# A change to a kernel

A Trainium2 kernel in Tile. Each change is traced through the code before it is run; then its result is given, and at the end why.

## The inputs

From the reference program:

~~~python
D_MODEL = 1024
BATCH = 1
SEQ = 256
DEPTH = 2
GRID_W = 64
CTX_LEN = 256
N_Q_HEADS = 8
N_KV_HEADS = 2
GQA_GROUP = N_Q_HEADS // N_KV_HEADS
HEAD_DIM = 64
ATTN_W = N_Q_HEADS * HEAD_DIM
KV_W = N_KV_HEADS * HEAD_DIM
ROPE_THETA = 10000.0
Q_BLOCK = 128
ATTN_SCALE = HEAD_DIM ** -0.5
CHUNK = 128
SG_GROUPS = 4
SG_GROUP_W = 128
SG_W = SG_GROUPS * SG_GROUP_W
FT_GROUPS = 4
FT_GROUP_W = 128
FT_W = FT_GROUPS * FT_GROUP_W
N_BRANCH = 3
BRANCH_W = 512
OFF_Q = 0
OFF_K = OFF_Q + ATTN_W
OFF_V = OFF_K + KV_W
OFF_U = OFF_V + KV_W
OFF_SGV = OFF_U + SG_W
OFF_FT = OFF_SGV + SG_W
OFF_GATE = OFF_FT + FT_W
IN_W = OFF_GATE + N_BRANCH * D_MODEL
D_FF = 2816
N_EXPERTS = 8
TOP_K = 2
D_FF_EXPERT = 3584
N_DENSE = (DEPTH + 1) // 2
N_MOE = DEPTH // 2
DEEPNORM_ALPHA = (2 * DEPTH) ** 0.25
DEEPNORM_BETA = (8 * DEPTH) ** -0.25
LN_EPS = 1e-6
RMS_EPS = 1e-6
kernel_name = "hybrid_gated_attn_sgmlp_fourier_moe_dit"
_drawn_inputs = setup_inputs
def setup_inputs(seed: int = 0) -> dict:
    key = jax.random.key(seed)
    ks = jax.random.split(key, 24)
    def nrm(k, shape, scale):
        return jax.random.normal(k, shape, jnp.float32) * scale
    d = D_MODEL
    col_scale = jnp.ones((IN_W,), jnp.float32).at[OFF_V:OFF_V + KV_W].set(DEEPNORM_BETA)
    return {
        'x': nrm(ks[0], (BATCH, SEQ, d), 1.0),
        'c': nrm(ks[1], (BATCH, d), 1.0),
        'ctx': nrm(ks[2], (BATCH, CTX_LEN, d), 1.0),
        'c_ctx': nrm(ks[3], (d,), 1.0),
        'w_mod': nrm(ks[4], (DEPTH, d, 6 * d), d ** -0.5),
        'b_mod': nrm(ks[5], (DEPTH, 6 * d), 0.02),
        'w_in': nrm(ks[6], (DEPTH, d, IN_W), d ** -0.5) * col_scale,
        'q_norm': 1.0 + nrm(ks[7], (DEPTH, HEAD_DIM), 0.02),
        'k_norm': 1.0 + nrm(ks[8], (DEPTH, HEAD_DIM), 0.02),
        'sg_w': nrm(ks[9], (DEPTH, SG_GROUPS, CHUNK, CHUNK), CHUNK ** -0.5),
        'sg_b': 1.0 + nrm(ks[10], (DEPTH, SG_GROUPS, CHUNK), 0.02),
        'w_branch': nrm(ks[11], (DEPTH, N_BRANCH, BRANCH_W, d), BRANCH_W ** -0.5),
        'w_out': nrm(ks[12], (DEPTH, d, d), d ** -0.5 * DEEPNORM_BETA),
        'ln1_g': 1.0 + nrm(ks[13], (DEPTH, d), 0.02),
        'ln1_b': nrm(ks[14], (DEPTH, d), 0.02),
        'ln2_g': 1.0 + nrm(ks[15], (DEPTH, d), 0.02),
        'ln2_b': nrm(ks[16], (DEPTH, d), 0.02),
        'ffn_w_gate': nrm(ks[17], (N_DENSE, d, D_FF), d ** -0.5),
        'ffn_w_up': nrm(ks[18], (N_DENSE, d, D_FF), d ** -0.5 * DEEPNORM_BETA),
        'ffn_w_down': nrm(ks[19], (N_DENSE, D_FF, d), D_FF ** -0.5 * DEEPNORM_BETA),
        'router': nrm(ks[20], (N_MOE, d, N_EXPERTS), d ** -0.5),
        'exp_w_gate': nrm(ks[21], (N_MOE, N_EXPERTS, d, D_FF_EXPERT), d ** -0.5),
        'exp_w_up': nrm(ks[22], (N_MOE, N_EXPERTS, d, D_FF_EXPERT), d ** -0.5 * DEEPNORM_BETA),
        'exp_w_down': nrm(ks[23], (N_MOE, N_EXPERTS, D_FF_EXPERT, d), D_FF_EXPERT ** -0.5 * DEEPNORM_BETA),
    }
def setup_inputs(seed=0):
    import zlib
    import numpy as np
    out = dict(_drawn_inputs(seed))
    spreads = {}
    factors = {'ctx': 8.0, 'b_mod': 3.443, 'q_norm': 38.826, 'k_norm': 38.886, 'sg_b': 24.69}
    for name, (base, spread) in spreads.items():
        noise = np.random.default_rng([zlib.crc32(name.encode()), seed]).standard_normal(out[name].shape)
        drawn = base * np.exp(spread * noise) if base else spread * noise
        out[name] = __import__('jax').numpy.asarray(drawn.astype(out[name].dtype))
    for name, factor in factors.items():
        out[name] = (out[name] * factor).astype(out[name].dtype)
    return out
~~~

## The kernel

This version passes the check below. Parts that the changes do not touch are left out, as marked.

~~~python
from collections import deque
from contextlib import ExitStack, contextmanager
from itertools import islice
import concourse.bass as bass
import concourse.tile as tile
from concourse import mybir
from concourse.bass import ds
F32 = mybir.dt.float32
F32R = mybir.dt.float32r
BF = mybir.dt.bfloat16
I32 = mybir.dt.int32
AF = mybir.ActivationFunctionType
OP = mybir.AluOpType
AX = mybir.AxisListType
D = 1024
T = 256
FF = 2816
FE = 3584
NE = 8
EPS = 1e-6
ALPHA = 4.0 ** 0.25
DEPTH = 2
# ... lines 23 to 29 stand in the diff
    'au0123456 bp ad0123456 bu0123456 cp bd0123456 cu0123456 dp cd0123456 du0123456 dd0123456',
)
U_FT, U_SGV, U_U, U_Q, U_KV, U_GATE = 0, 2, 4, 6, 8, 9
MOD_GROUPS = ((0, 2), (1, 3), (4, 5), (6, 8), (7, 9), (10, 11))
class Act:
    def __init__(self, hi=None, lo=None):
        self.h, self.l = hi or [], lo or []
    def parts(self, kt, b):
        i, j = divmod(kt, 4)
        s = slice(b * 128, (b + 1) * 128)
        return self.h[i][:, j, s], self.l[i][:, j, s] if self.l else None
class Joint:
    def __init__(self):
        self.h, self.l = [], []
    def parts(self, kt, b):
        i, j = divmod(kt, 2)
        s = slice(b * 128, (b + 1) * 128)
        return self.h[i][:, j, s], self.l[i][:, j, s]
class Pair:
    def __init__(self, kind):
        self.kind, self.flat, self.aT, self.sums, self.work, self.done = kind, {}, {}, None, {}, 0
        self.shared = self.py = None
        self.small = (False, kind == 'mixed')
class Mixed:
    def __init__(self, first, second):
        self.first, self.second = first, second
    def parts(self, kt, i):
        if i:
            return self.second[:, kt, :], None
        return self.first[:, 0, kt, :], self.first[:, 1, kt, :]
class Side:
    def __init__(self, gen):
        self.gen, self.done, self.result = gen, False, None
    def step(self):
        if not self.done:
            try:
                next(self.gen)
            except StopIteration as e:
                self.done, self.result = True, e.value
def ahead(gen, n):
    q = deque()
    for item in gen:
        q.append(item)
        if len(q) > n:
            yield q.popleft()
    yield from q
def mixer_units(l, s):
    inu = lambda u, n=512: [(('w_inu', l, u + i), n) for i in range(n // 256)]
    one = lambda u: [(('w_inu', l, u), 512)]
    P = one(U_FT) + one(U_SGV) + one(U_FT + 1) + one(U_SGV + 1) + inu(U_U) + inu(U_Q)
    if s == 'L':
        P += inu(U_KV, 256) * 2
    gate = lambda n, hh: inu(U_GATE + (n * 2 + hh) * 2)
    branch = lambda n, hh: [(('w_branchu', l, n, hh), 512)]
    for n in (2, 1):
        for hh in range(2):
            P += gate(n, hh) + branch(n, hh)
    P += gate(0, 0) + gate(0, 1) + branch(0, 0) + branch(0, 1)
    return P + [(('w_outu', l, u), 512) for u in range(4)]
def ffn_units():
    f = lambda a, b, n=512: [(('ffnu', u), n) for u in range(a, b)]
    up = lambda c: f(4 * c, 4 * c + 4) if c < 5 else f(20, 22, 256)
    last = up(5) + f(30, 33, 1024)
    return up(0) + up(0) + up(1) + f(22, 26) + up(2) + up(3) + f(26, 30) + up(4) + last + last
class Net:
    def __init__(self, ctx, tc, I, O):
        self.tc, self.nc, self.I, self.O = tc, tc.nc, I, O
        self.side, self.slow, self.ticks, self.slow_every = deque(), deque(), 0, 3
        self.rate, self.credit = 1.0, 0.0
        pool = lambda name, **k: ctx.enter_context(tc.tile_pool(name=name, **k))
        self.const = pool("const", bufs=1)
        self.t4p = pool("t4", bufs=18)
        self.t2p = pool("t2", bufs=7)
        self.u2p = pool("u2", bufs=4)
        self.smp = pool("sm", bufs=16)
        self.xp = pool("xp", bufs=4)
        self.psum = [tc.tile_pool(name=n, bufs=b, space=bass.MemoryType.PSUM)
                     for n, b in (("ps", 4), ("sd", 2), ("pt", 2))]
        self.ps, self.sd, self.pt = (p.__enter__() for p in self.psum)
        self.dram = pool("dr", bufs=1, space=bass.MemoryType.DRAM)
# ... lines 110 to 113 left out
    def kt4(self, shape, dt=F32):
        return self.mixc.tile(shape, dt, name="kt4", tag="kt4", bufs=2)
    def g4(self, shape, dt=F32):
        return self.g4p.tile(shape, dt, name="g4", tag="g4")
    def u2(self, shape, dt=F32):
        return self.u2p.tile(shape, dt, name="u2", tag="u2")
# ... lines 120 to 122 left out
        return self.ps.tile(list(shape), dt, name="mm", tag="mm")
# ... lines 124 to 126 left out
        return self.pt.tile(list(shape), dt, name="tr", tag="tr")
# ... lines 128 to 170 left out
    def mm3(self, out, a, w, first, last):
        (ah, al), (wh, wl) = a, w
        mm = self.nc.tensor.matmul
        mm(out, ah, wh, start=first, stop=False)
        mm(out, ah, wl, start=False, stop=False)
        mm(out, al, wh, start=False, stop=last)
# ... lines 177 to 186 left out
                    hi = self.hip.tile([128, a2, n], F32R, name="hi", tag="hi")
# ... lines 188 to 191 left out
        w, o, hi, lo = next(self.stream)
# ... lines 193 to 198 left out
    def linear(self, act, units, n, outs, k0=0, first=True, last=True):
        a = 2048 // n
        nk = a * len(units)
        for u, what in enumerate(units):
            for _ in range(2):
                o, hi, lo = self.half(what)
                for b, out in outs:
                    for j in range(hi.shape[1]):
                        kt = u * a + o + j
                        self.mm3(out, act.parts(k0 + kt, b), (hi[:, j, :], lo[:, j, :]),
                                 first and kt == 0, last and kt == nk - 1)
# ... lines 210 to 253 left out
        nc, I, c = self.nc, self.I, self.const
# ... lines 255 to 279 left out
        nc, I, c = self.nc, self.I, self.mixc
# ... lines 281 to 290 left out
        hi = c.tile([128, 2, 128], F32R, name="dch")
# ... lines 292 to 298 left out
    def layer_consts(self, l):
        nc, I, c = self.nc, self.I, self.mixc
# ... lines 301 to 304 left out
        self.sgb = c.tile([128, 4], F32, name="sgb", bufs=2)
        nc.sync.dma_start(self.sgb, I['sg_bT'][l])
        self.gn, self.tab = {}, {}
        for w in ('q', 'k'):
            g = c.tile([128, 64], F32, name=w + "g", bufs=2)
            nc.sync.dma_start(g, I[w + '_norm'][l].partition_broadcast(128))
            t = c.tile([128, 2, 2, 64], F32, name=w + "tab", bufs=2)
# ... lines 312 to 318 left out
    def g_mod(self, l, g, acc=None, load=None):
        nc, I = self.nc, self.I
# ... lines 321 to 344 left out
        mc = self.const.tile([128, 2, 2, 4], F32, name=f"mc{g}", bufs=2)
# ... lines 346 to 380 left out
    def g_modulate(self, act, tiles, l, s, which, t4=None, kind=None):
# ... lines 382 to 406 left out
        ps = [self.mmps((128, n)) for _ in range(2)]
# ... lines 408 to 434 left out
        ps = self.zcols(l, act, U_KV, 256)
# ... lines 436 to 466 left out
        ps = self.zcols(l, act, U_Q)
# ... lines 468 to 538 left out
        py = None
# ... lines 540 to 552 left out
    def g_sgv(self, gs):
# ... lines 554 to 556 left out
        for b in range(2):
            g = gs[b]
# ... lines 559 to 603 left out
    def g_fourier(self, fh, fl):
# ... lines 605 to 608 left out
        for g in range(0, 6, 2):
            if g < 4:
                p = self.sdps((128, 2, 256))
                for i in range(2):
                    gs = slice((g + i) * 128, (g + i + 1) * 128)
                    for b in range(2):
                        self.mm3(p[:, i, :], (fh[:, b, gs], fl[:, b, gs]), self.dl[b], b == 0, b == 1)
# ... lines 616 to 634 left out
        ps = self.zcols(l, act, U_GATE + (n * 2 + hh) * 2)
# ... lines 636 to 639 left out
    def out_kept(self, aT, ps, w, b, u):
        for o, hi, lo in (k[1:] for k in w if k[0] == u):
            for j in range(2):
                self.mm3(ps[b][u % 2], aT.parts(4 * (u // 2) + o + j, b), (hi[:, j, :], lo[:, j, :]),
# ... lines 644 to 658 left out
    def residual_half(self, x, hh, p, gate, alpha, sums=None):
# ... lines 660 to 662 left out
        nc.vector.tensor_mul(t, p, gate[:, s])
# ... lines 664 to 683 left out
    def mixer(self, l, s, act, kv_c=None, early=None):
        nc, I = self.nc, self.I
        self.rate = (1.9, 1.85, 1.95)[2 * l + (s == 'C')]
        zf, zv = ([self.mmps() for _ in range(2)] for _ in range(2))
        lin = lambda u, z, k: self.linear(act, [('w_inu', l, u + k)], 512, list(enumerate(z)), k0=4 * k,
                                          first=k == 0, last=k == 1)
# ... lines 690 to 704 left out
        gs = []
        for b in range(2):
            g = self.u2([128, 4, 128])
            nc.scalar.activation(g, zv[b].rearrange("p (g d) -> p g d", d=128), AF.Gelu_apprx_tanh)
            gs.append(g)
        sv = self.spawn(self.g_sgv(gs))
        ps = self.zcols(l, act, U_U)
# ... lines 712 to 742 left out
        ps = [[self.mmps() for _ in range(2)] for _ in range(2)]
# ... lines 744 to 749 left out
        for u in range(4):
            if u == 2:
                self.need(tr)
            self.linear(aT, [('w_outu', l, u)], 512, [(b, ps[b][u % 2]) for b in range(2)],
                        k0=4 * (u // 2), first=u < 2, last=u >= 2)
        return [self.finish(s, ps, rows)]
    def ffn(self, sL, sC):
        nc, I = self.nc, self.I
        acts, aT = {'L': self.need(sL)}, Joint()
        def up(c, ss):
# ... lines 760 to 766 left out
            gs = []
            for w in range(2):
# ... lines 769 to 785 left out
                for g, p in enumerate(z):
                    if w == 0:
                        a = self.u2([128, 2, 256])
                        nc.scalar.activation(a, p, AF.Silu)
                        gs.append(a)
                    else:
                        nc.vector.tensor_mul(gs[g], gs[g], p)
            t0 = 2 * (c % 2)
            for g, a in enumerate(gs):
# ... lines 795 to 800 left out
        def down(p):
            for hh in range(2):
                ps = [self.mmps() for _ in range(4)]
                for k in range(2):
                    self.linear(aT, [('ffnu', 22 + 4 * p + 2 * hh + k)], 512, list(enumerate(ps)), k0=4 * k,
                                first=k == 0, last=k == 1)
                for i, s in enumerate('LC'):
                    for b in range(2):
                        self.residual_half(self.x[s][b], hh, ps[2 * i + b], rows[s], ALPHA if p == 0 else 1.0)
            aT.h.clear()
            aT.l.clear()
# ... lines 812 to 818 left out
        down(0)
        up(2, 'LC')
        up(3, 'LC')
        down(1)
# ... lines 823 to 825 left out
        def last(s):
# ... lines 827 to 831 left out
            for k in range(3):
                for _ in range(2):
                    o, hi, lo = self.half(('ffnu', 30 + k))
                    kt = 2 * k + o
                    for b in range(2):
                        for hh in range(2):
                            c = slice(hh * 512, (hh + 1) * 512)
                            self.mm3(ps[b][hh], aT.parts(kt, b + 2 * (s == 'C')), (hi[:, 0, c], lo[:, 0, c]),
# ... lines 840 to 842 left out
        return last
    def moe_consts(self):
        nc, I, c = self.nc, self.I, self.moec
# ... lines 846 to 851 left out
        self.iota = {'whole': it[:, 0:3:2], 'mixed': it[:, 0:2], 'tiny': it[:, 3:5]}
# ... lines 853 to 857 left out
        self.before = ld('before', [128, 2, 8, 8])
# ... lines 859 to 862 left out
    def last_out(self, aT, rows, ps, w):
# ... lines 864 to 909 left out
        last = turn(0, xn0)
        with self.tc.issue_after(last.ins):
# ... lines 912 to 934 left out
        mm = nc.tensor.matmul
# ... lines 936 to 961 left out
        valid = self.sm([128, 6, 2])
        V.tensor_reduce(valid.rearrange("p a b -> p (a b)"), a, op=OP.add, axis=AX.X)
        ld = self.sm([128, 6])
        V.tensor_tensor(ld, ef[:, :, 0], ef[:, :, 1], op=OP.not_equal)
        self.ldb = c.tile([128, 6], I32, name="ldb")
        V.tensor_mul(self.ldb, ld, valid[:, :, 1])
        few, k = self.sm([128, 2, 8]), self.sm([128, 2])
        for i, most in ((0, 64.5), (1, 32.5)):
            V.scalar_tensor_tensor(few[:, i, :], p[:, 16:24], most, a[:, 2 * STATIC_PAIRS - 3 + i, :],
                                   op0=OP.is_gt, op1=OP.mult)
        V.tensor_reduce(k[:, 0:1], few.rearrange("p a b -> p (a b)"), op=OP.add, axis=AX.X)
        self.kind = c.tile([128, 1], I32, name="kind")
        V.scalar_tensor_tensor(self.kind, ld[:, 0:1], 2.0, k[:, 0:1], op0=OP.mult, op1=OP.add)
        gid = self.t2([128, 2, 8])
        V.scalar_tensor_tensor(gid, ib[:, None, :].to_broadcast([128, 2, 8]), 128.0,
                               p[:, 0:16].rearrange("p (b e) -> p b e", b=2), op0=OP.mult, op1=OP.add)
        for k in range(2):
            t = self.t2([128, 2, 8])
            V.scalar_tensor_tensor(t, rank, float(k), gid, op0=OP.is_equal, op1=OP.mult)
            V.tensor_reduce(self.gms[:, 0, k, :], t, op=OP.add, axis=AX.X)
        return L, rank, valid
    def choices(self, L, rank, valid, j0):
        nc, c = self.nc, self.moec
        V = nc.vector
        np_ = self.sm([128, 1])
        V.tensor_reduce(np_, valid[:, :, 0], op=OP.add, axis=AX.X)
        V.tensor_scalar_max(self.npairs, np_, float(STATIC_PAIRS))
        ms = self.sm([128, 2, 2])
        for k in range(2):
            t = self.sm([128, 2, 8])
            V.scalar_tensor_tensor(t, rank, float(k), L, op0=OP.is_equal, op1=OP.mult)
            V.tensor_reduce(ms[:, k, :], t, op=OP.add, axis=AX.X)
        d = self.sm([128, 2])
        V.tensor_sub(d, ms[:, 1, :], ms[:, 0, :])
        ex = self.sm([128, 2])
        nc.scalar.activation(ex, d, AF.Exp)
        V.tensor_scalar_add(d, ex, 1.0)
        V.reciprocal(self.gate[:, 0, :], d)
        V.tensor_mul(self.gate[:, 1, :], ex, self.gate[:, 0, :])
        for j in set(range(1, STATIC_PAIRS + 1)) - {j0}:
            V.tensor_scalar_add(self.gms[:, j], self.gms[:, 0], -256.0 * j)
    def long(self, shape, dt):
        if self.nlong == self.longs:
            return self.t4(shape, dt)
        self.nlong += 1
        return self.longp.tile(shape, dt, name="long", tag="long", bufs=self.longs)
    def g_pair_prep(self, gm, t4=None, kind='whole'):
        nc = self.nc
        iota = self.iota[kind]
        G = []
        for b in range(2):
            t = self.t2([128, 2, 128])
            nc.vector.tensor_scalar(t, iota, gm[:, 0, b:b + 1], None, op0=OP.is_equal)
            g = self.gp.tile([128, 256], F32R, name="G", tag="G", bufs=4)
            nc.vector.scalar_tensor_tensor(g.rearrange("p (a t) -> p a t", a=2), iota, gm[:, 1, b:b + 1], t,
                                           op0=OP.is_equal, op1=OP.add)
            G.append(g)
        n = 128 if kind == 'tiny' else 256
        def gathered(kt2):
            p = self.trps([128, 2, n])
            for m in range(2):
                c = slice((2 * kt2 + m) * 128, (2 * kt2 + m + 1) * 128)
                for b in range(2):
                    for i in range(2):
                        nc.tensor.matmul(p[:, m, :], self.xs[b][i][:, c], G[b][:, :n], start=b + i == 0,
                                         stop=b + i == 2)
            return p
        if kind == 'tiny':
            act = self.t4([128, 8, 128])
            for kt2 in range(4):
                self.modulated(act[:, 2 * kt2:2 * kt2 + 2, :], gathered(kt2), 1, 'L', 1, kt2)
                yield
            return act, G
        act = Act()
        yield from self.g_modulate(act, gathered, 1, 'L', 1, t4, kind)
        return act, G
    def g_pair_gates(self, gm, G, tiny=False):
        nc = self.nc
        V = nc.vector
        p = self.trps([128, 2, 256], F32R)
        for i in range(2):
            for b in range(2):
                nc.tensor.transpose(p[:, i, b * 128:(b + 1) * 128], G[b][:, i * 128:(i + 1) * 128], self.identr)
        GT = self.gp.tile([128, 2, 256], F32R, name="GT", tag="GT")
        nc.scalar.activation(GT, p.bitcast(F32), AF.Copy)
        yield
        ge = [self.sm([128, 4]) for _ in range(3)]
        for i in range(3):
            V.tensor_scalar(ge[i], gm.rearrange("p k b -> p (k b)"), 128.0 * i, None, op0=OP.is_ge)
        gc = self.sm([128, 2, 2])
        for i in range(2):
            t = self.sm([128, 4])
            V.tensor_sub(t, ge[i], ge[i + 1])
            V.tensor_mul(t, t, self.gate.rearrange("p k b -> p (k b)"))
            V.tensor_add(gc[:, i, :], t[:, 0:2], t[:, 2:4])
        gs = self.gp.tile([128, 2, 2, 2], F32R, name="gs", tag="gs")
        V.tensor_copy(gs[:, :, :, 0], gc)
        V.tensor_sub(gs[:, :, :, 1], gc, gs[:, :, :, 0].bitcast(F32))
        p = self.trps([128, 2, 2])
        gate = self.gp.tile([128, 2], F32, name="gslot", tag="gslot")
        if tiny:
            for i in range(2):
                for h in range(2):
                    for b in range(2):
                        nc.tensor.matmul(p[:, i, :], G[b][:, h * 128:(h + 1) * 128], gs[:, i, b, :],
                                         start=h + b == 0, stop=h + b == 2)
            for i in range(2):
                s = slice(64 * i, 64 * i + 64)
                V.tensor_reduce(gate[s, 0:1], p[s, i, :], op=OP.add, axis=AX.X)
            yield
            return GT, gate
        for i in range(2):
            for b in range(2):
                nc.tensor.matmul(p[:, i, :], G[b][:, i * 128:(i + 1) * 128], gs[:, i, b, :], start=b == 0, stop=b == 1)
        V.tensor_reduce(gate, p, op=OP.add, axis=AX.X)
        yield
        return GT, gate
    def scatter(self, ys, GT, alpha, b, hh, sums=None):
        p = self.mmps()
        if 'tiny' in ys:
            for k in range(2):
                self.nc.tensor.matmul(p, GT[:, hh, b * 128:(b + 1) * 128], ys['tiny'][k], start=k == 0, stop=k == 1)
        else:
            for i in range(2):
                for k in range(2):
                    self.nc.tensor.matmul(p, GT[:, i, b * 128:(b + 1) * 128], ys[i, hh][k],
                                          start=i + k == 0, stop=i + k == 2)
        self.residual_half(self.x['L'][b], hh, p, self.m5, alpha, sums)
    def g_scatter(self, ys, GT, alpha):
        for hh in range(2):
            for b in range(2):
                self.scatter(ys, GT, alpha, b, hh)
                yield
    def g_final(self, ys, GT, alpha, g, beta):
        nc = self.nc
        sums = [self.sm([128, 2]) for _ in range(2)]
        for hh in range(2):
            for b in range(2):
                self.scatter(ys, GT, alpha, b, hh, sums[b])
            yield
        nm = [self.stats_by_sum(self.x['L'][b], sums[b]) for b in range(2)]
        for b in range(2):
            nmu, r = nm[b]
            y = self.t4([128, 1024])
            for hh in range(2):
                s = slice(hh * 512, (hh + 1) * 512)
                nc.vector.scalar_tensor_tensor(y[:, s], self.x['L'][b][:, s], nmu, g[:, s], op0=OP.add, op1=OP.mult)
            for hh in range(2):
                s = slice(hh * 512, (hh + 1) * 512)
                nc.vector.scalar_tensor_tensor(y[:, s], y[:, s], r, beta[:, s], op0=OP.mult, op1=OP.add)
                nc.sync.dma_start(self.O['out'][0, b * 128:(b + 1) * 128, s], y[:, s])
            yield
    def pair_regs(self, j):
        nc = self.nc
        jj = slice(j, j + 1) if isinstance(j, int) else ds(j, 1)
        ex = [nc.sync.value_load(self.ei[0:1, i, jj], min_val=0, max_val=NE - 1) for i in range(2)]
        return ex, {k: getattr(nc, k).value_load(self.ldb[0:1, jj], min_val=0, max_val=1)
                    for k in ('sync', 'scalar', 'vector')}
    def expert_halves(self, plan, one=None, tiny=()):
        nc = self.nc
        regs = {} if one is None else {0: ([one], None)}
        singles = deque(u for j, u in plan if j == 0) if one is not None else ()
        kept = {}
        def parts(u, rs, rv=None):
            n = 512 if u < 56 else 1024
            hi = self.hip.tile([128, 1024 // n, n], F32R, name="hi", tag="hi")
            lo = self.lop.tile([128, 1024 // n, n], F32R, name="lo", tag="lo")
            hf, lf = (a.rearrange("p a n -> p (a n)") for a in (hi, lo))
            nc.scalar.activation(hf, rs, AF.Copy)
            nc.vector.tensor_sub(lf, rs if rv is None else rv, hf.bitcast(F32))
            return hi, lo
        for j, u in plan:
            key = j if isinstance(j, int) else 'loop'
            if key not in regs:
                regs[key] = self.pair_regs(j)
            ex, ldb = regs[key]
            if one is not None and j == 0:
                if u not in kept:
                    raw = self.rawp.tile([128, 2, 1024], F32, name="rp", tag="rp")
                    us = [singles.popleft() for _ in range(min(2, len(singles)))]
                    assert us[0] == u
                    for i, v in enumerate(us):
                        nc.sync.dma_start(raw[:, i, :], self.I['expu'][ds(ex[0], 1), v].squeeze(0))
                    kept.update((v, raw[:, i, :]) for i, v in enumerate(us))
                hi, lo = parts(u, kept.pop(u))
# ... lines 1147 to 1149 left out
            raw = self.rawp.tile([128, 2, 1024], F32, name="rp", tag="rp")
            for i in range(2):
                nc.sync.dma_start(raw[:, i, :], self.I['expu'][ds(ex[i], 1), u].squeeze(0),
                                  **({'cond': ldb['sync']} if i and j not in tiny else {}))
            if j in tiny:
                yield from ((i, raw[:, i, :], None) for i in range(2))
                continue
            yield 0, *parts(u, raw[:, 0, :])
            yield 1, *parts(u, *(raw[:, ds(ldb[k], 1), :].squeeze(1) for k in ('scalar', 'vector')))
    def gate_up_one(self, P, c):
        nc = self.nc
        gs = []
        for w in range(2):
# ... lines 1163 to 1175 left out
            for g in range(2):
                if w == 0:
                    t = self.u2([128, 2, 256])
                    nc.scalar.activation(t, z[g], AF.Silu)
                    gs.append(t)
                else:
                    nc.vector.tensor_mul(gs[g], gs[g], z[g])
        P.aT[c] = act = Act()
        self.act_tiles(act)
        def split():
            for g in range(2):
                self.split(act.h[0][:, 2 * g:2 * g + 2, :], act.l[0][:, 2 * g:2 * g + 2, :], gs[g])
# ... lines 1188 to 1190 left out
    def gate_up(self, P, c):
        nc = self.nc
        zs = []
        for w in range(2):
            z = [self.mmps() for _ in range(2)]
            zs.append(z)
            for k in range(0, 8, 2):
                yield
                for i, hi, lo in islice(self.stream, 2):
                    for m in range(2):
                        self.mm3(z[i], P.act.parts(k + m, i), (hi[:, m, :], lo[:, m, :]), k + m == 0, k + m == 7)
                    self.tick()
            if w == 0:
                gs = []
                for i in range(2):
                    t = self.u2([128, 512])
                    nc.scalar.activation(t, z[i], AF.Silu)
                    gs.append(t)
        for i in range(2):
            nc.vector.tensor_mul(gs[i], gs[i], zs[1][i])
        P.flat[c] = self.spawn_first(self.g_turned(gs))
# ... lines 1212 to 1215 left out
    def mm_item(self, P, i, out, x, w, first, last):
        if P.small[i]:
            self.nc.tensor.matmul(out, x[0], w[0], start=first, stop=False)
            self.nc.tensor.matmul(out, x[0], w[1], start=False, stop=last)
        else:
            self.mm3(out, x, w, first, last)
# ... lines 1222 to 1225 left out
    def gate_up_mixed(self, P, c):
        nc = self.nc
        gs = []
        def item(z):
# ... lines 1230 to 1233 left out
            gs.append(t)
        def gate(z):
            yield from item(z)
            nc.scalar.activation(gs[0][0:64], gs[0][0:64], AF.Silu)
        def up(z, a, b):
# ... lines 1239 to 1243 left out
            nc.vector.tensor_mul(gs[0][0:64], gs[0][0:64], gs[1][0:64])
            yield
            p = self.trps([128, 4, 1, 64])
            for k in range(4):
                nc.tensor.transpose(p[:, k, 0, :], gs[0][0:64, k * 128:(k + 1) * 128], self.ident[0:64, 0:64])
            self.split_halves(b, p)
            return a, b
        for w in range(2):
            self.settle(P)
            z = [self.mmps() for _ in range(2)]
            for k in range(0, 8, 2):
                yield
                for i, hi, lo in islice(self.stream, 2):
                    for m in range(2):
                        kt = k + m
                        self.mm_item(P, i, z[i], P.act.parts(kt, i), (hi[:, m, :], lo[:, m, :]), kt == 0, kt == 7)
                    self.tick()
            if w == 0:
                g = self.u2([128, 512])
                nc.scalar.activation(g, z[0], AF.Silu)
                P.flat[c] = self.spawn_first(gate(z[1]))
# ... lines 1265 to 1301 left out
    def down_tiny(self, P, cs):
        if P.py is None:
            P.py = self.mmps()
        for c in cs:
            for k in range(4):
                yield
                if k == 0:
                    self.need(P.flat.pop(c))
                    t = P.aT.pop(c)[:, c % 4]
                h, q = divmod(k, 2)
                raws = [r for _, r, _ in islice(self.stream, 2)]
                for i in range(2):
                    x = t[:, q, 64 * i + 32 * h:64 * i + 32 * h + 32]
                    for hh in range(2):
                        o = 64 * i + 32 * hh
                        self.nc.tensor.matmul(P.py[o:o + 32, :], x, raws[i][:, hh * 512:(hh + 1) * 512],
                                              start=c + k == 0, stop=c + k == 9)
                self.tick()
                self.tick()
        return P.py
    def g_turned(self, gs):
        t = self.t4([128, 4, 256])
        for b in range(2):
            p = self.trps()
            for c in range(4):
                self.tr(p[:, c, :], gs[b][:, c * 128:(c + 1) * 128])
# ... lines 1328 to 1344 left out
    def down(self, P, cs, last=False):
        py = [[self.mmps() for _ in range(2)] for _ in range(2)]
        parts = {}
        def prepare(c):
            parts[c] = self.spawn_first(self.g_parts(P, c) if P.kind in ('whole', 'mixed') else
                                        self.after([P.flat.pop(c)]))
        prepare(cs[0])
        for n, c in enumerate(cs):
            for k in range(4):
                yield
                if k == 0:
                    self.need(parts[c])
                    if n + 1 < len(cs):
                        prepare(cs[n + 1])
                    act = P.aT.pop(c)
                split = last and c == cs[-1] and k >= 2
                if split and k == 3:
                    continue
                units = list(islice(self.stream, 4)) if split else islice(self.stream, 2)
                for hs in ((0,), (1,)) if split else ((0, 1),):
                    for m, (i, hi, lo) in enumerate(units):
                        kt = k + m // 2
                        for hh in hs:
                            s = slice(hh * 512, (hh + 1) * 512)
                            x, w = act.parts(kt, i), (hi[:, 0, s], lo[:, 0, s])
                            first, end = n == 0 and kt == 0, c == cs[-1] and kt == 3
                            self.mm_item(P, i, py[i][hh], x, w, first, end)
                        self.tick()
        return py
    def partial(self, P, py):
        nc = self.nc
        if P.kind == 'tiny':
            return
        first = P.sums is None
        if first:
            P.sums = [self.t4([128, 1024]) for _ in range(2)]
        for i in range(2):
            for hh in range(2):
                s = P.sums[i][:, hh * 512:(hh + 1) * 512]
                if first:
                    nc.scalar.activation(s, py[i][hh], AF.Copy)
                else:
                    nc.vector.tensor_add(s, s, py[i][hh])
    def weighed(self, P, py):
        nc = self.nc
        GT, gate = self.need(P.gates)
        if P.kind == 'tiny':
            y = self.t4([128, 2, 512], F32R)
            nc.scalar.activation(y[:, 0, :], py, AF.Copy, scale=gate[:, 0:1])
            nc.vector.scalar_tensor_tensor(y[:, 1, :], py, gate[:, 0:1], y[:, 0, :].bitcast(F32),
                                           op0=OP.mult, op1=OP.subtract)
            return {'tiny': (y[:, 0, :], y[:, 1, :])}, GT
        if P.sums is not None:
            self.partial(P, py)
        ys = {}
        for hh in range(2):
            for i in range(2):
                y = self.t4([128, 2, 512], F32R)
                yh, yl = y[:, 0, :], y[:, 1, :]
                v = py[i][hh] if P.sums is None else P.sums[i][:, hh * 512:(hh + 1) * 512]
                nc.scalar.activation(yh, v, AF.Copy, scale=gate[:, i:i + 1])
                nc.vector.scalar_tensor_tensor(yl, v, gate[:, i:i + 1], yh.bitcast(F32),
                                               op0=OP.mult, op1=OP.subtract)
                ys[i, hh] = (yh, yl)
        return ys, GT
    def start_pair(self, prep, gm, kind='whole'):
        P = Pair(kind)
        P.act, G = self.need(prep)
        P.gates = self.spawn(self.g_pair_gates(gm, G, kind == 'tiny'))
        return P
    def moe(self, logits):
        nc, c = self.nc, self.moec
        gms = self.gms
        routed = self.route(logits)
        self.npairs = c.tile([128, 1], I32, name="npairs")
        self.gate = c.tile([128, 2, 2], F32, name="gate")
        self.m5 = c.tile([128, 1024], F32, name="m5")
        first = nc.sync.value_load(self.ei[0:1, 0, 0:1], min_val=0, max_val=NE - 1)
        for p in reversed(self.psum):
            p.__exit__(None, None, None)
        kind = nc.values_load(self.kind[0:1, 0:1], min_val=0, max_val=3)
        with self.tc.If(kind < 1) as cmp:
            with self.tc.block(schedule_with_timeline_sim=True), self.weight_pools(5, 5, 0):
                self.experts(routed, SCHEDULE[0], first, True)
        with cmp.Else():
            with self.tc.If(kind < 2) as cmp2:
                with self.tc.block(schedule_with_timeline_sim=True), self.weight_pools(5, 4, 3):
                    self.experts(routed, SCHEDULE[1], first)
            with cmp2.Else():
                with self.tc.block(schedule_with_timeline_sim=True), self.weight_pools(5, 4, 0):
                    self.experts(routed, SCHEDULE[2])
        g = c.tile([128, 2, 2], F32, name="gidv")
        nc.vector.tensor_copy(g, gms[:, STATIC_PAIRS])
        n = nc.values_load(self.npairs[0:1, 0:1], min_val=STATIC_PAIRS, max_val=MAX_PAIRS)
        with self.weight_pools(5, 4, 0), self.tc.For_i(STATIC_PAIRS, n) as it:
            self.stream = ahead(self.expert_halves([(it, u) for u in range(84)]), 2)
            P = self.start_pair(self.spawn(self.g_pair_prep(g)), g)
            for x in range(7):
                deque(self.gate_up(P, x), 0)
            rows = [self.row(self.I[r][1]) for r in ('ln2_g', 'ln2_b')]
            ys, GT = self.weighed(P, self.need(Side(self.down(P, list(range(7)), True))))
            self.need(self.spawn(self.g_final(ys, GT, 1.0, *rows)))
            nc.vector.tensor_scalar_add(g, g, -256.0)
    @contextmanager
    def weight_pools(self, raw, split, long):
        with ExitStack() as ctx:
            pool = lambda name, bufs: ctx.enter_context(self.tc.tile_pool(name=name, bufs=bufs))
            self.rawp, self.hip, self.lop = pool("rawp", raw), pool("whi", split), pool("wlo", split)
            self.ps, self.pt = (ctx.enter_context(self.tc.tile_pool(name=n, bufs=b, space=bass.MemoryType.PSUM))
                                for n, b in (("ps", 6), ("pt", 2)))
            self.tight = False
            self.longp, self.nlong, self.longs = pool("long", 1) if long else None, 0, long
            yield
    def experts(self, routed, schedule, one=None, small=False):
        nc, gms = self.nc, self.gms
        kinds = {0: 'whole' if one is None else 'one'}
        if small:
            kinds.update({STATIC_PAIRS - 2: 'mixed', STATIC_PAIRS - 1: 'tiny'})
        work = {'whole': self.gate_up, 'one': self.gate_up_one, 'mixed': self.gate_up_mixed, 'tiny': self.gate_up_tiny}
        def prep(j):
            kind = kinds.get(j, 'whole')
            return self.g_pair_prep(gms[:, j], None if j else self.long, 'whole' if kind == 'one' else kind)
        order = [[('abcd'.index(w[0]), w[1], [int(x) for x in w[2:]]) for w in t.split('+')]
                 for t in schedule.split()]
        j0 = order[0][0][0]
        if j0:
            nc.vector.tensor_scalar_add(gms[:, j0], gms[:, 0], -256.0 * j0)
        preps = {j0: Side(prep(j0))}
        self.need(preps[j0])
        self.choices(*routed, j0)
        def m5():
            self.gate_row(1, 1, 'L', self.m5)
            yield
        self.slow.append(Side(m5()))
        self.rate = 1.0
        span = {'u': (0, 8), 'g': (0, 4), 'h': (4, 8)}
        def units(j, w, cs):
            return [56 + 4 * c + k for c in cs for k in range(4)] if w == 'd' else \
                [8 * c + k for c in cs for k in range(*span[w])]
        def merged(parts):
            us = [units(*p) for p in parts]
            return [(i, u) for _, i, u in sorted(((k + 0.5) / len(v), i, u) for i, v in enumerate(us)
                                                 for k, u in enumerate(v))]
        def up(P, w, cs):
            for c in cs:
                if c not in P.work:
                    P.work[c] = work[P.kind](P, c)
                    next(P.work[c])
                for _ in range(*span[w]):
                    yield
                    next(P.work[c], None)
            if w in 'uh' and cs[-1] == 6:
                P.act = P.shared = None
        steps = [t for t in order if t[0][1] != 'p']
        self.stream = ahead(self.expert_halves([(t[i][0], u) for t in steps for i, u in merged(t)], one,
                                               [j for j in kinds if kinds[j] == 'tiny']), 2)
        pairs, sc, alpha = {}, None, ALPHA
        for n, parts in enumerate(order):
            if parts[0][1] == 'p':
                preps[parts[0][0]] = self.spawn(prep(parts[0][0]))
                continue
            last = n == len(order) - 1
            rows = [self.row(self.I[r][1]) for r in ('ln2_g', 'ln2_b')] if last else None
            gens = []
            self.tight = len(parts) > 1 and any(p[1] == 'd' for p in parts)
            for j, w, cs in parts:
                if j not in pairs:
# ... lines 1512 to 1518 stand in the diff
                j, w, cs = parts[i]
                try:
                    next(gens[i])
                    continue
                except StopIteration as e:
                    py = e.value
                if w != 'd':
                    continue
                P = pairs[j]
                P.done += len(cs)
                if P.done < 7:
                    self.partial(P, py)
                    continue
                ys, GT = self.weighed(P, py)
                sc = self.spawn(self.g_final(ys, GT, alpha, *rows) if last else self.g_scatter(ys, GT, alpha))
                alpha = 1.0
                del pairs[j], P
        self.need(sc)
        for w in list(self.side) + list(self.slow):
            self.need(w)
        self.side.clear()
        self.slow.clear()
    def run(self, upto=99):
        tc = self.tc
        self.mc, self.gd = {}, {}
        rawpool = tc.tile_pool(name="raw", bufs=4)
        g4pool = tc.tile_pool(name="g4", bufs=2)
        mixpool = tc.tile_pool(name="mixc", bufs=1)
        hipool = tc.tile_pool(name="whi", bufs=4)
        lopool = tc.tile_pool(name="wlo", bufs=4)
        pools = (hipool, lopool, rawpool, g4pool, mixpool)
        self.hip, self.lop, self.rawp, self.g4p, self.mixc = (p.__enter__() for p in pools)
        self.setup()
        self.stream = ahead(self.halves(mixer_units(0, 'L') + mixer_units(0, 'C') + ffn_units() +
                                        mixer_units(1, 'L')), 2)
        self.load_x('L')
        self.mod_bias()
        nL = Side(self.g_norm(self.x['L']))
        self.need(nL)
        xT = []
        for kt2 in range(4):
            t = self.t2([128, 2, 256])
            self.nc.scalar.activation(t, self.x_turned(nL.result, kt2), AF.Copy)
            xT.append(t)
        self.need(Side(self.g_mod(0, 0)))
        hL = Act()
        mL = Side(self.g_modulate(hL, lambda k: xT[k], 0, 'L', 0))
        for _ in range(2):
            mL.step()
        def load(src):
            w = [self.t4([128, 2, 512]) for _ in range(2)]
            for i in range(2):
                self.nc.sync.dma_start(w[i].rearrange("p a n -> p (a n)"), src[:, i * 1024:(i + 1) * 1024])
            return w
        modB = Side(self.g_mod(0, 1, self.sdps, load))
        calls = []
        def early():
            calls.append(1)
            if len(calls) == 1:
                modB.step()
                modB.step()
                def rest():
                    self.need(modB)
                    yield
                    self.need(mL)
                self.side.append(Side(rest()))
            elif len(calls) == 2:
                self.need(modB)
                self.need(mL)
            else:
                self.load_x('C')
                self.mix_consts()
                self.layer_consts(0)
                calls.append(self.modulate([], 0, 'C', 0))
                self.spawn_slow(self.g_mod(0, 2))
        wL = self.mixer(0, 'L', hL, lambda: self.kv(0, self.need(calls[-1]), 'C'), early)
        hC = calls[-1].result
        ms = [self.spawn_slow(self.g_mod(0, g)) for g in (3, 4, 5)]
        sL = self.modulate(wL + ms[:2], 0, 'L', 1, self.slow)
        wC = self.mixer(0, 'C', hC)
# ... lines 1599 to 1603 left out
        last = self.ffn(sL, sC)
        wL = last('L')
# ... lines 1606 to 1608 left out
        wC = last('C')
# ... lines 1610 to 1617 left out
        with ExitStack() as ctx:
            pool = lambda name, bufs: ctx.enter_context(tc.tile_pool(name=name, bufs=bufs))
            self.moec = pool("moec", 1)
            self.gp = pool("gp", 2)
# ... lines 1622 to 1627 left out
def host_arrays(inputs):
# ... lines 1629 to 1702 left out
    tiny = np.full((2, 2, 2, 32), -1e6, f)
    for h in range(2):
        tiny[h, :, h] = t[:, 0, :32]
    out['iota'] = np.tile(np.concatenate([it, tiny.reshape(2, 128)])[None], (128, 1, 1))
# ... lines 1707 to 1716 left out
    I = {k: nc.dram_tensor("in_" + k, a.shape, mybir.dt.from_np(a.dtype), kind="ExternalInput").ap()
         for k, a in arrays.items()}
# ... lines 1719 to 1724 left out
~~~

## The check

Each version is built for the chip and then run in the instruction-level simulator with its race detector on. The run must end, and the outputs must be finite and agree with the reference within bounds. A version can fail by a data race, a semaphore race, a deadlock, NaN or inf, wrong values, a read of memory that it has not written, or a refusal by the build. The simulator fills memory that was never written with NaN and refuses most reads of bytes that still belong to an earlier tile. Tile gives a tile its slot at its first write; tiles of one tag take their slots in the order in which the code first writes them, while other ready work may be reordered; a deadlock over slots is found when the kernel is built.

## Change 1, to the kernel above

~~~diff
--- before.py
+++ after.py
@@ -23,7 +23,7 @@
 STATIC_PAIRS = 4
 MAX_PAIRS = 6
 SCHEDULE = (
-    'bu0123456 cp ap bd0123456 cu01+au0 cu23+au1 cu4 cu56+ad01 dp cd0123456+au2 du0123+au34 du456+ad234 '
+    'bu01 dp bu23456+du0 cp ap bd0123456 cu01+au0 cu23+au1 cu4 cu56+ad01 cd0123456+au2 du123+au34 du456+ad234 '
     'dd0123+au56 dd45+ad56 dd6',
     'au0 bp au1 bu012 ad01 bu345 au2 bu6 cp bd0123456 au3 cu01 ad23 cu234 au4 cu56 dp cd0123456 au5 du0 '
     'ad45 du123 au6 du45 ad6 du6 dd0123456',
@@ -1512,7 +1512,7 @@
                     pairs[j] = self.start_pair(preps.pop(j), gms[:, j], kinds.get(j, 'whole'))
                 tiny = pairs[j].kind == 'tiny'
                 g = up(pairs[j], w, cs) if w != 'd' else \
-                    self.down_tiny(pairs[j], cs) if tiny else self.down(pairs[j], cs, last)
+                    self.down_tiny(pairs[j], cs) if tiny else self.down(pairs[j], cs, last and len(parts) == 1)
                 next(g)
                 gens.append(g)
             for i, _ in merged(parts):
~~~

### Trace

1. Hunk by hunk.
- Hunk 1 rewrites `SCHEDULE[0]`. `dp` and `du0` move ahead of `cp ap bd`, `bu` is divided at chunk 2, and `du123` replaces `du0123`. It touches when pair 3 is prepared and started, and so the lifetimes of tags "t4", "G", "GT", "gs", "gslot" and "tr".
- Hunk 2 passes `last and len(parts) == 1` to `self.down`. It touches only the unit order in the last step.

2. Hunk 2 first. The last words are `dd6` (schedule 0), `dd0123456` (schedule 1) and, for schedule 2, a string ending in `dd0123456`. Each is a single part, so `len(parts) == 1` is true where `last` is true. In schedule 0 pair 3 is tiny and goes to `down_tiny` anyway. The value is unchanged.

3. Coverage of units. With `kinds`, a=0 is 'one', b=1 'whole', c=2 'mixed', d=3 'tiny'. New b ups: 01 + 23456. d ups: 0, 123, 456. c ups: 01, 23, 4, 56. a ups: 0, 1, 2, 34, 56; a downs: 01, 234, 56. All seven chunks are present, and `expert_halves` is built from the same `merged(t)` as the consumer, so the stream stays matched. `preps.pop(3)` in step `bu23456+du0` finds the entry set by `dp`. No wrong index here.

4. Tag "G", `bufs=4`, two per prep. Order of first writes: b, d, c, a. c's two need b's gates done; a's two need d's gates done. Both gates are spawned at `start_pair`, before `cp` and `ap`. That tag has enough slots.

5. Tags "GT" and "gslot" come from `self.gp = pool("gp", 2)` with no own `bufs`, so two slots each. `start_pair` spawns `g_pair_gates`, which writes both. `weighed` reads `gate` and `scatter` reads `GT`; in `experts` both run only when `P.done` reaches 7. How many pairs are between start and weighing at once?
- Old order: b; then c and a (b weighed at the end of `bd`); c weighed at the end of `cd`; then d starts beside a. The maximum is 2.
- New order: b and d from `bu23456+du0`. b is weighed after `bd`. In `cu01+au0` both c and a start, while d stays open until `dd6`. That makes d, c, a: three.

6. Slots by hand. GT: slot 0 = b, slot 1 = d. After b's `g_scatter`, slot 0 = c. a's GT needs slot 0 (c released by c's scatter, after `cd0123456+au2`) or slot 1 (d released after `dd6`). The same holds for "gslot": a's gate needs c's gate, last read in c's `weighed`.

7. Is that only a delay, since Tile may reorder ready work? In a's gates, `p = self.trps([128, 2, 256], F32R)` is filled by four transposes and is read only by `nc.scalar.activation(GT, p.bitcast(F32), AF.Copy)`, which waits for the GT slot. Its PSUM slot therefore stays taken. The next `p = self.trps([128, 2, 2])` is freed only by `V.tensor_reduce(gate, p, ...)`, which waits for a "gslot" slot. Its inputs come from `G`, `gs` and `self.gate`, all available ("gs" has two slots and is only used briefly). The pool "pt" has 2 buffers for tag "tr", so both are held until c has been weighed.

8. Does c need a "tr" tile before it is weighed? `gate_up_mixed` does `p = self.trps([128, 4, 1, 64])` for each chunk, and `down` for c consumes those results through `act.parts`. All seven chunks are needed for `py`, then `weighed`, then `g_scatter`. So c's later transposes wait for "tr", "tr" waits for a's GT and gate, and those wait for c's weighing and scatter. The ring closes.

9. Could a's gates be traced after c's scatter instead? They are spawned when `cu01+au0` opens. That step makes 24 `next(gens[i])` trips, and `gate_up_mixed` ticks per item. At `self.rate = 1.0` the queue holds b's four scatter steps and two gates of a few yields each. The bodies of `spawn` and `tick` are left out; still, `cu23`, `cu4`, `cu56` and all of `cd` follow, a long run of ticks before c's scatter is spawned, and that scatter is queued behind. The gates come first on the printed lines.

10. Other places. d's act from `self.t4([128, 8, 128])` now stays live through `bd` and `cd`, which adds load on the 18 "t4" slots; the exact count needs left-out lines. An excess could end in the same way. No new operand or unwritten name appears.

11. Weighing. The GT/gslot/tr ring lies in the first `If` branch, which is built whatever the routing, and reordering cannot open it. It is met when the slots are assigned in the build. The forecast is a deadlock over slots.

Verdict before the run: it deadlocks (chance of passing: 5 in 100).

### Result

The version deadlocked.

~~~text
DeadlockException: Deadlock detected!
Tile GT_13492 (needed by I-13493, InstActivation from kernel.py::1046) is waiting for a slot of tag 'GT' (without tag= or offset=, a tile's tag is its name) of pool 'gp' (bufs=2); all of that tag's slots are held by GT_11262, GT_13423.
Tile gslot_13523 (needed by I-13528, InstTensorReduce from kernel.py::1076) is waiting for a slot of tag 'gslot' (without tag= or offset=, a tile's tag is its name) of pool 'gp' (bufs=2); all of that tag's slots are held by gslot_11283, gslot_13460.
Tile tr_13765 (needed by I-13766, InstMatmult from kernel.py::178) is waiting for a slot of tag 'tr' (without tag= or offset=, a tile's tag is its name) of pool 'pt' (bufs=2); all of that tag's slots are held by tr_13487, tr_13522.
Tile u2_13771 (needed by I-13774, InstTensorTensor from kernel.py::1215) is waiting for a slot of tag 'u2' (without tag= or offset=, a tile's tag is its name) of pool 'u2' (bufs=4); all of that tag's slots are held by u2_13589, u2_13606, u2_13720, u2_13722.
Tile mm_14075 (needed by I-14109, InstMatmult from kernel.py::1218) is waiting for a slot of tag 'mm' (without tag= or offset=, a tile's tag is its name) of pool 'ps' (bufs=6); all of that tag's slots are held by mm_13592, mm_13750, mm_13751, mm_13915, mm_13916, mm_14074.
Tile hi_14186 (needed by I-14188, InstActivation from kernel.py::1130) is waiting for a slot of tag 'hi' (without tag= or offset=, a tile's tag is its name) of pool 'whi' (bufs=5); all of that tag's slots are held by hi_14065, hi_14081, hi_14132, hi_14161, hi_14169.
Tile rp_14335 (needed by I-14336, InstDMACopy from kernel.py::1152) is waiting for a slot of tag 'rp' (without tag= or offset=, a tile's tag is its name) of pool 'rawp' (bufs=5); all of that tag's slots are held by rp_14183, rp_14218, rp_14243, rp_14265, rp_14300.
If the tiles on a line above must be live at the same time, raise bufs= for their tag or give some of them another tag.
  line 1720, in kernel: with _tile.TileContext(nc) as tc:
~~~

## Trying a fix

Steps 5 to 8 found it: GT_13492 and gslot_13523 wait on two slots each, so tr_13487 and tr_13522 stay held and tr_13765 cannot start. The repair must keep pair 0's gates from queueing before pair 2's scatter; deferring them needs no extra buffer.

~~~diff
--- before.py
+++ after.py
@@ -1408,8 +1408,9 @@
                 ys[i, hh] = (yh, yl)
         return ys, GT
-    def start_pair(self, prep, gm, kind='whole'):
+    def start_pair(self, prep, gm, kind='whole', late=False):
         P = Pair(kind)
         P.act, G = self.need(prep)
-        P.gates = self.spawn(self.g_pair_gates(gm, G, kind == 'tiny'))
+        gates = self.g_pair_gates(gm, G, kind == 'tiny')
+        P.gates = gates if late else self.spawn(gates)
         return P
     def moe(self, logits):
@@ -1496,4 +1497,6 @@
             if w in 'uh' and cs[-1] == 6:
                 P.act = P.shared = None
+                if small and P.kind == 'one':
+                    P.gates = self.spawn(P.gates)
         steps = [t for t in order if t[0][1] != 'p']
         self.stream = ahead(self.expert_halves([(t[i][0], u) for t in steps for i, u in merged(t)], one,
@@ -1510,5 +1513,5 @@
             for j, w, cs in parts:
                 if j not in pairs:
-                    pairs[j] = self.start_pair(preps.pop(j), gms[:, j], kinds.get(j, 'whole'))
+                    pairs[j] = self.start_pair(preps.pop(j), gms[:, j], kinds.get(j, 'whole'), small and j == 0)
                 tiny = pairs[j].kind == 'tiny'
                 g = up(pairs[j], w, cs) if w != 'd' else \
~~~

Pair 0's gates are now spawned when `au56` ends, after pair 2's scatter is queued, so only pairs 3 and 0 then need GT and gslot. Its two G tiles live longer, but no later pair of this branch asks for G. No space is added. The remaining risk is the 18 t4 slots: pair 3's activation and its first chunk stay live through pair 2's work, and the count rests on left-out lines. Chance of passing: 66 in 100.

The patched version passed the check.

The run confirms that queueing pair 0's gates at the end of `au56` breaks the ring, and that the 18 "t4" slots suffice; the forecast's worry there rested on left-out lines. The patched version was not run on a chip. The patch cures the fault and leaves the new schedule whole. That the repair "must" defer these gates was too strict: the message also names a higher `bufs` or another tag for tiles that must be live together. It gives up the early start of pair 0's gates and holds its two G tiles longer.

## Why change 1 failed

A slot is handed on only after the last reader of the tile in it, and reordering ready work cannot free one whose readers wait, directly or through other work, for a slot that the asker's own work holds; the rule comes from the message and the code. In the passing kernel `dp` (the prep alone) came just before c's down, and `du0123`, which starts d, came after it. At most two pairs were therefore open between `start_pair` and `weighed`, as many as `gp` has slots for "GT" and for "gslot".

On a chip. The build stops while the instructions are being ordered, so no program exists and nothing reaches a chip.

The trace in hindsight. The forecast before the run of change 1 was right. Steps 5 and 6 decided it by counting the pairs between `start_pair` and `weighed`, and step 7 named the two held 'tr' tiles.

Recounted, these hold: 24 trips in `cu01+au0` (16 + 8), four yields in `g_scatter`, 'G' with four slots at two per prep.

Step 8 names the printed transposes of `gate_up_mixed`. The reported waiter `tr_13765` is an InstMatmult in a left-out line, so its pair is likely c or a and stays unproved. Step 9 rested on the unseen bodies of `spawn` and `tick`; the result bears out that a's gates were ahead of c's release, and the patched version, which moves only those gates, passes. Step 10 left the "t4" load open; the patched version settles that it fits.

To carry over. When a schedule string moves a pair's start earlier, count for each tag written at the start and read at the end how many pairs are open at once, and compare with its `bufs`. Then see which slots of other tags the blocked work holds, in PSUM or SBUF, that the slot's owner still needs; unless the slot's owner waits, directly or through other work, for the blocked work, a count above `bufs` only delays.
